# A change to a kernel

A Trainium2 kernel in raw Bass. Each change is traced through the code before it is run; then its result is given, and at the end why.

## The inputs

From the reference program:

~~~python
D_MODEL = 1024
BATCH = 1
SEQ = 256
DEPTH = 2
EPS = 1e-6
ROPE_THETA = 10000.0
BLOCK = 128
MLA_HEADS = 4
MLA_Q_RANK = 256
MLA_KV_RANK = 128
MLA_NOPE = 128
MLA_ROPE = 64
MLA_V = 128
MLA_QK = MLA_NOPE + MLA_ROPE
MLA_WIDTH = MLA_HEADS * MLA_V
SWA_HEADS = 8
SWA_KV_HEADS = 2
SWA_HEAD_DIM = 64
WINDOW = 128
SWA_WIDTH = SWA_HEADS * SWA_HEAD_DIM
MIX_WIDTH = MLA_WIDTH + SWA_WIDTH
IN_SPLITS = (MLA_Q_RANK, MLA_KV_RANK, MLA_ROPE,
             SWA_HEADS * SWA_HEAD_DIM, SWA_KV_HEADS * SWA_HEAD_DIM, SWA_KV_HEADS * SWA_HEAD_DIM)
IN_COLS = sum(IN_SPLITS)
D_FF = 2816
kernel_name = "hybrid_mla_swa_sink_macaron"
_drawn_inputs = setup_inputs
def setup_inputs(seed: int = 0) -> dict:
    key = jax.random.key(seed)
    ks = iter(jax.random.split(key, 32))
    def w(shape, fan_in):
        return jax.random.normal(next(ks), shape, jnp.float32) * (fan_in ** -0.5)
    def gain(shape):
        return 1.0 + 0.02 * jax.random.normal(next(ks), shape, jnp.float32)
    L = DEPTH
    return {
        "x": jax.random.normal(next(ks), (BATCH, SEQ, D_MODEL), jnp.float32),
        "ffn1_norm": gain((L, D_MODEL)),
        "ffn1_w_gate": w((L, D_MODEL, D_FF), D_MODEL),
        "ffn1_w_up": w((L, D_MODEL, D_FF), D_MODEL),
        "ffn1_w_down": w((L, D_FF, D_MODEL), D_FF),
        "mix_norm": gain((L, D_MODEL)),
        "w_in": w((L, D_MODEL, IN_COLS), D_MODEL),
        "mla_q_a_norm": gain((L, MLA_Q_RANK)),
        "mla_w_q_b": w((L, MLA_Q_RANK, MLA_HEADS * MLA_QK), MLA_Q_RANK),
        "mla_kv_a_norm": gain((L, MLA_KV_RANK)),
        "mla_w_kv_b": w((L, MLA_KV_RANK, MLA_HEADS * (MLA_NOPE + MLA_V)), MLA_KV_RANK),
        "mla_q_norm": gain((L, MLA_QK)),
        "mla_k_norm": gain((L, MLA_QK)),
        "swa_q_norm": gain((L, SWA_HEAD_DIM)),
        "swa_k_norm": gain((L, SWA_HEAD_DIM)),
        "swa_sinks": 0.5 * jax.random.normal(next(ks), (L, SWA_HEADS), jnp.float32),
        "mla_out_norm": gain((L, MLA_WIDTH)),
        "swa_out_norm": gain((L, SWA_WIDTH)),
        "w_o": w((L, MIX_WIDTH, D_MODEL), MIX_WIDTH),
        "ffn2_norm": gain((L, D_MODEL)),
        "ffn2_w_gate": w((L, D_MODEL, D_FF), D_MODEL),
        "ffn2_w_up": w((L, D_MODEL, D_FF), D_MODEL),
        "ffn2_w_down": w((L, D_FF, D_MODEL), D_FF),
    }
def setup_inputs(seed=0):
    import zlib
    import numpy as np
    out = dict(_drawn_inputs(seed))
    spreads = {}
    factors = {'ffn1_norm': 4.358,
     'mla_q_a_norm': 6.119,
     'mla_kv_a_norm': 3.104,
     'mla_q_norm': 6.181,
     'mla_k_norm': 6.209,
     'swa_q_norm': 6.41,
     'swa_k_norm': 6.016,
     'swa_sinks': 30.481,
     'mla_out_norm': 11.49,
     'swa_out_norm': 11.419,
     'ffn2_norm': 7.879}
    for name, (base, spread) in spreads.items():
        noise = np.random.default_rng([zlib.crc32(name.encode()), seed]).standard_normal(out[name].shape)
        drawn = base * np.exp(spread * noise) if base else spread * noise
        out[name] = __import__('jax').numpy.asarray(drawn.astype(out[name].dtype))
    for name, factor in factors.items():
        out[name] = (out[name] * factor).astype(out[name].dtype)
    return out
~~~

## The kernel

This version passes the check below. Parts that the changes do not touch are left out, as marked.

~~~python
from contextlib import ExitStack
import concourse.bass as bass
from concourse import mybir
ALU = mybir.AluOpType
ACT = mybir.ActivationFunctionType
AX_X = mybir.AxisListType.X
F32 = mybir.dt.float32
F32R = mybir.dt.float32r
BF16 = mybir.dt.bfloat16
P = 128
D = 1024
SEQ = 256
DEPTH = 2
TB = SEQ // P
KD = D // P
EPS = 1e-6
FF = 2816
GC = 256
NG = FF // GC
QR, KVR = 256, 128
MH, NOPE, ROPE, MV = 4, 128, 64, 128
SH, SKV, SD = 8, 2, 64
MLA_QK = NOPE + ROPE
MLA_SCALE = MLA_QK ** -0.5
SWA_SCALE = SD ** -0.5
# ... lines 26 to 29 left out
FFN_UNITS = 3 * NG
MIX_UNITS = 10
LU = 2 * FFN_UNITS + MIX_UNITS
FFN_AT = (0, FFN_UNITS + MIX_UNITS)
MIX_AT = FFN_UNITS
NORMS = 4
# ... lines 36 to 69 left out
SLOT = unit_slots()
FREED = {u: n + 1 for n, u in enumerate(units_in_freed_order())}
# ... lines 72 to 78 stand in the diff
        def pb(name, shape):
            return ctx.enter_context(nc.psum_tensor(name, shape, F32))
        def sem(name):
            return ctx.enter_context(nc.semaphore(name))
        def heads(ap, n):
            return ap.rearrange("p (n d) -> p n d", n=n)
        raw = sb("raw", [P, RAW, HC])
        whi = sb("whi", [P, UNITS, 2 * HC], F32R)
        wlo = sb("wlo", [P, UNITS, 2 * HC], F32R)
        x = sb("x", [P, TB, D])
# ... lines 89 to 100 stand in the diff
        work = sb("work", [P, 4, 512])
        silu = heads(work[:, 0, :], TB)
        h = heads(work[:, 1, :], TB)
        gate_b, gate_s = work[:, 2, 0:SEQ], work[:, 2, SEQ:512]
        silu_w, up_b = work[:, 3, 0:SEQ], work[:, 3, SEQ:512]
# ... lines 106 to 112 stand in the diff
        kt = sb("kt", [P, 7, TB, P])
        v_mla = sb("v_mla", [P, TB, MH * MV])
        v_swa = sb("v_swa", [P, TB, SKV * SD])
        ident = sb("ident", [P, P])
        ident_b = sb("ident_b", [P, P], BF16)
# ... lines 118 to 126 stand in the diff
        ss_pe = sb("ss_pe", [P, TB, 1])
        ss_m = sb("ss_m", [P, TB, 8])
        rs_m = sb("rs_m", [P, TB, 8])
        top = sb("top", [P, 2, 4])
        shift = sb("shift", [P, 2, 4])
# ... lines 132 to 135 left out
        maxi = sb("maxi", [P, 2, 4])
        UV = [pb(f"UV{t}", [P, 2, 512]) for t in range(TB)]
        A = [pb(f"A{t}", [P, 2, 512]) for t in range(TB)]
        raw_landed = [sem(f"raw_landed{r}") for r in range(RAW)]
        hi_done = sem("hi_done")
        split_done = sem("split_done")
        unit_freed = sem("unit_freed")
        x_loaded = [sem("x_loaded0"), sem("x_loaded1")]
        rope_loaded = sem("rope_loaded")
        gain_loaded = [sem("gain_loaded0"), sem("gain_loaded1")]
        small_loaded = sem("small_loaded")
        const_ready = sem("const_ready")
        pool_step = sem("pool_step")
        x_ready = sem("x_ready")
        ss_ready = sem("ss_ready")
# ... lines 151 to 156 stand in the diff
        silu_done = sem("silu_done")
        h_ready = sem("h_ready")
        block_done = sem("block_done")
        gate_copied = sem("gate_copied")
# ... lines 161 to 166 left out
        h_w_split = sem("h_w_split")
# ... lines 168 to 170 left out
        sum_ready = sem("sum_ready")
# ... lines 172 to 174 left out
        latent_rstd = sem("latent_rstd")
# ... lines 176 to 181 left out
        swa_rstd = sem("swa_rstd")
# ... lines 183 to 186 left out
        mla_rstd = sem("mla_rstd")
# ... lines 188 to 197 left out
        attn_ready = sem("attn_ready")
# ... lines 199 to 209 stand in the diff
            return i * 2 + ((l * 2 + f) * SUBS + (g - 1) * 2 + c + 1)
# ... lines 211 to 213 left out
        def whi_half(unit, half):
            return whi[:, SLOT[unit], half * HC:(half + 1) * HC]
        def wlo_half(unit, half):
            return wlo[:, SLOT[unit], half * HC:(half + 1) * HC]
        def spread(ap, n):
            return ap.unsqueeze(2).to_broadcast([P, ap.shape[1], n])
# ... lines 220 to 230 left out
        def _(sp):
            sp.dma_start(x[:, 0, :], x_in[0:P, :]).then_inc(x_loaded[0], 16)
            with sp.Fori(0, DEPTH * LU * 2 // RAW) as i:
                for r in range(RAW):
                    sp.wait_ge(split_done, i * RAW + (r + 1))
# ... lines 236 to 250 stand in the diff
            pool.memset(ident_b[:], 0.0)
            pool.memset(masks[:], 0.0).then_inc(pool_step, 1)
            pool.wait_ge(pool_step, 1)
# ... lines 254 to 257 left out
                               base=0, pattern=[[1, P]], channel_multiplier=-1)
# ... lines 259 to 299 stand in the diff
                    mla(l, t)
# ... lines 301 to 308 stand in the diff
                n, freed = half_no(unit, half), freed_before(unit)
                act.wait_ge(raw_landed[n % RAW], i * (16 * 6 // RAW) + 16 * (n // RAW + 1))
                if half == 0 and freed:
                    act.wait_ge(unit_freed, i * 3 + freed)
                act.activation(whi_half(unit, half), raw[:, n % RAW, :], ACT.Copy).then_inc(hi_done, 1)
            def attn_squares(l, t, seg):
# ... lines 315 to 335 stand in the diff
            def ht_high(l, f, t):
                act.wait_ge(ht_psum, ffn_no(l, f, t))
                act.activation(ht_hi[:, 0:2, t, :], heads(UV[t][:, 1, 0:GC], 2), ACT.Copy).then_inc(ht_hi_done, 1)
            def gate_copy(l, f, g, c, i=0):
                act.wait_ge(block_done, 2 * sub_no(l, f, g, c, i) - 1)
                act.activation(gate_b, UV[c][:, 0, SEQ:512], ACT.Copy).then_inc(gate_copied, 1)
            def silu_wide(l, f, g, c, i=0):
                act.wait_ge(gate_summed, sub_no(l, f, g, c, i))
                act.activation(silu_w, gate_s, ACT.Silu).then_inc(silu_w_done, 1)
            def up_copy(l, f, g, c, i=0):
                act.wait_ge(block_done, 2 * sub_no(l, f, g, c, i))
                act.activation(up_b, UV[c][:, 1, SEQ:512], ACT.Copy).then_inc(up_copied, 1)
            def h_high(l, f, g, c, i=0):
                act.wait_ge(h_w_ready, sub_no(l, f, g, c, i))
                act.activation(wide_h(g, c)[0], heads(h_w, TB), ACT.Copy).then_inc(h_w_hi_done, 1)
# ... lines 351 to 411 stand in the diff
                    ffn_group(l, f, 3, i)
# ... lines 413 to 418 stand in the diff
                               scale=QR ** -0.5, accum_out=ss_c[:, t, 0:1])
                act.activation(work[:, 1, 384:384 + KVR], A[t][:, 0, QR:QR + KVR], ACT.Square,
                               scale=KVR ** -0.5, accum_out=ss_c[:, t, 1:2])
# ... lines 422 to 425 left out
                act.activation(swa_raw[:, 0:512], A[t][:, 1, :], ACT.Copy)
# ... lines 427 to 435 stand in the diff
                act.activation(act_hi[:, t, 0:3, :], UV[t][:, 1, 0:384], ACT.Copy).then_inc(latent_hi_done, 1)
            def mla_parts(l, t):
                act.wait_ge(mla_done, l * TB + (t + 1))
                for p, src in enumerate([UV[t][:, 0, :], A[t][:, 0, :]]):
                    for c in range(p * MH, (p + 1) * MH):
                        sq = act.activation(squares[:, c * NOPE:(c + 1) * NOPE], src[:, (c % MH) * NOPE:(c % MH + 1) * NOPE],
# ... lines 442 to 471 left out
            def probs_copy(l, t, b):
                w = len(BANKS[t][b][1]) * (t + 1) * P
                act.wait_ge(pt_psum, bank_no(l, t, b) + 1)
                act.activation(probs_t[:, b % 2, 0:w], UV[t][:, 0, 0:w], ACT.Copy).then_inc(pt_ready, 1)
            norm_squares(0, 0, 0)
            act.dma_start(x[:, 1, :], x_in[P:2 * P, :]).then_inc(x_loaded[1], 16)
            for b in range(2):
                split(0, b)
                norm_hi(0, 0, 0, [b])
# ... lines 481 to 494 stand in the diff
                latent_and_window(l, 0)
# ... lines 496 to 542 left out
                norm_hi(l, 3, 0)
# ... lines 544 to 549 stand in the diff
            def split(unit, half, i=0):
                n = half_no(unit, half)
                dve.wait_ge(hi_done, i * 6 + (n + 1))
# ... lines 553 to 566 stand in the diff
                for b in range(2):
                    w = slice(b * 512, (b + 1) * 512)
# ... lines 569 to 578 stand in the diff
                dve.wait_ge(silu_done, ffn_no(l, f, t))
                dve.tensor_tensor(h[:, t, :], silu[:, t, :], UV[t][:, 0, GC:2 * GC], ALU.mult
                                  ).then_inc(h_ready, 1)
            def ht_low(l, f, t):
                dve.wait_ge(ht_hi_done, ffn_no(l, f, t))
                dve.tensor_tensor(ht_lo[:, 0:2, t, :], heads(UV[t][:, 1, 0:GC], 2), ht_hi[:, 0:2, t, :].bitcast(F32),
                                  ALU.subtract).then_inc(ht_ready, 1)
# ... lines 586 to 591 left out
            def wide_product(l, f, g, c, i=0):
                dve.wait_ge(up_summed, sub_no(l, f, g, c, i))
                dve.wait_ge(silu_w_done, sub_no(l, f, g, c, i))
                dve.tensor_tensor(h_w, silu_w, up_s, ALU.mult).then_inc(h_w_ready, 1)
            def h_low(l, f, g, c, i=0):
                dve.wait_ge(h_w_hi_done, sub_no(l, f, g, c, i))
                hi, lo = wide_h(g, c)
                dve.tensor_tensor(lo, heads(h_w, TB), hi.bitcast(F32), ALU.subtract).then_inc(h_w_split, 1)
# ... lines 600 to 640 stand in the diff
                    split(at + 1, 0)
                if f == 1:
# ... lines 643 to 661 stand in the diff
                    ffn_group(l, f, 3, i)
                last_group(l, f)
            def rotate(src, first, n, t, ready):
                dst = heads(qkn[:, first:first + n // 2, :].rearrange("p a b -> p (a b)"), n)
                src, tmp = heads(src, n), heads(rot_tmp[:, 0:n * ROPE], n)
# ... lines 667 to 672 left out
                last = dve.tensor_tensor(dst, dst, tmp, ALU.add)
                if ready:
# ... lines 675 to 681 stand in the diff
                                         sgain[:, SG_KVA:SG_KVA + KVR], ALU.mult, ALU.mult
                                         ).then_inc(latent_ready, 1)
            def window_sums(l, t):
                dve.wait_ge(swa_copied, l * TB + (t + 1))
                flat = work[:].rearrange("p a b -> p (a b)")
                dve.reduce_sum(ss_s[:, t, :], heads(flat[:, 0:640], 10), axis=AX_X).then_inc(swa_ss, 1)
            def window_norm(l, t):
                dve.wait_ge(swa_rstd, l * TB + (t + 1))
# ... lines 690 to 754 left out
            def latent_result(l, t):
# ... lines 756 to 758 left out
                dve.tensor_tensor(heads(attn[:, 0:512], MH), heads(UV[t][:, 1, :], MH),
                                  spread(rden[:, t, 0:MH], MV), ALU.mult).then_inc(attn_ready, 1)
            def window_result(l, t):
# ... lines 762 to 766 left out
                dve.tensor_tensor(heads(attn[:, 512:], SH), heads(UV[t][:, 1, :], SH),
# ... lines 768 to 793 stand in the diff
                dve.wait_ge(rope_loaded, 16)
# ... lines 795 to 839 left out
                norm_lo(l, 3, 0)
                ffn(l, 1)
# ... lines 842 to 849 stand in the diff
                pe.wait_ge(split_done, i * 6 + (RAW + half_no(unit, half) + 1))
            def product(dst, hi, lo, w_hi, w_lo, start, stop, freed=0):
                first = pe.matmul(dst, hi, w_hi, start=start, stop=False, skip_group_check=True)
                if freed:
                    first.then_inc(unit_freed, freed)
                pe.matmul(dst, hi, w_lo, start=False, stop=False, skip_group_check=True)
# ... lines 856 to 865 stand in the diff
                if c % 4 == 0:
                    pe.wait_ge(act_ready, 2 * norm_no(l, k, t) + c // 4 + 1)
            def up_rows(l, f, t, chunks, freed=0):
                unit = l * LU + FFN_AT[f]
                for k in chunks:
                    activations(l, 3 * f, t, k)
                    u, hf = unit + k // 4, k // 2 % 2
                    if t == 0 and k % 2 == 0:
                        half_split(u, hf)
                    w = slice((k % 2) * 512, (k % 2 + 1) * 512)
                    last = product(UV[t][:, 0, :], act_hi[:, t, k, :], act_lo[:, t, k, :],
                                   whi_half(u, hf)[:, w], wlo_half(u, hf)[:, w], k == 0, k == KD - 1,
                                   freed if k == chunks[0] else 0)
                if chunks[-1] == KD - 1:
                    last.then_inc(up_done, 1)
            def transpose_h(l, f, t):
                pe.wait_ge(h_ready, ffn_no(l, f, t))
# ... lines 883 to 902 stand in the diff
                    pe.wait_ge(ht_ready, ffn_no(l, f, t))
                else:
                    pe.wait_ge(h_w_split, sub_no(l, f, g, c, i))
                if t == 0:
                    half_split(unit, c, i)
                hi, lo = wide_h(g, c)
                for n in range(2):
                    w = slice(n * 512, (n + 1) * 512)
# ... lines 911 to 917 stand in the diff
                down(l, f, g - 1, 1, 0, i, freed=1)
                down(l, f, g - 1, 1, 1, i)
                columns(l, f, g, 1, 0, i, freed=1)
                columns(l, f, g, 1, 1, i)
# ... lines 922 to 936 stand in the diff
                down(l, f, 0, 1, 0, freed=1)
# ... lines 938 to 944 left out
                    ffn_step(l, f, 3, i)
                g = NG - 1
                columns(l, f, g, 0, 0)
                columns(l, f, g, 0, 1)
                columns(l, f, g, 1, 0, freed=1)
# ... lines 950 to 963 stand in the diff
                    activations(l, 1, t, k)
                    if t == 0:
                        half_split(u, hf)
                    freed = k == 0 if t == 0 else k % 2 == 0 and k > 0
                    for n in range(2):
                        w = slice(n * 512, (n + 1) * 512)
                        last = product(A[t][:, n, :], act_hi[:, t, k, :], act_lo[:, t, k, :],
                                       whi_half(u, hf)[:, w], wlo_half(u, hf)[:, w], k == 0, k == KD - 1,
                                       freed and n == 0)
                if chunks[-1] == KD - 1:
                    last.then_inc(main_done, 1)
# ... lines 975 to 1053 left out
            def values(l, t, b):
# ... lines 1055 to 1059 left out
                for j, hd in enumerate(hs):
                    for c in range(t + 1):
# ... lines 1062 to 1066 left out
                        last = pe.matmul(dst, probs_t[:, b % 2, (j * (t + 1) + c) * P:(j * (t + 1) + c + 1) * P], v,
                                         start=c == 0, stop=c == t, skip_group_check=True)
                last.then_inc(pv_done, 1)
            def output_chunk(l, t, k):
# ... lines 1071 to 1073 left out
                    half_split(u, hf)
                for n in range(2):
# ... lines 1076 to 1092 stand in the diff
                input_main(l, 1, range(2, 4))
                latent_products(l, 0)
# ... lines 1095 to 1139 left out
def kernel(**inputs):
# ... lines 1141 to 1154 left out
        def down(f, g):
            out.extend(a[f"ffn{f + 1}_w_down"][l][g * GC:(g + 1) * GC].reshape(2, P, HC))
# ... lines 1157 to 1162 left out
        at = np.cumsum([0, QR, KVR, ROPE, SH * SD, SKV * SD, SKV * SD])
        cq, ckv, kpe, qs, ks, vs = (w[:, at[j]:at[j + 1]] for j in range(6))
# ... lines 1165 to 1175 left out
    f32 = np.float32
    stream = np.stack([t for l in range(DEPTH) for t in halves(l)])
# ... lines 1178 to 1183 stand in the diff
    inv = 1.0 / (f32(10000.0) ** (np.arange(0, ROPE, 2, dtype=f32) / f32(ROPE)))
# ... lines 1185 to 1191 stand in the diff
    result = nc.dram_tensor("out", (SEQ, D), F32, kind="ExternalOutput").ap()
# ... lines 1193 to 1195 left out
~~~

## The check

Each version is built for the chip and then run in the instruction-level simulator with its race detector on. The run must end, and the outputs must be finite and agree with the reference within bounds. A version can fail by a data race, a semaphore race, a deadlock, NaN or inf, wrong values, a read of memory that it has not written, or a refusal by the build. The simulator fills memory that was never written with NaN and refuses most reads of bytes that still belong to an earlier tile.

## Change 1, to the kernel above

~~~diff
--- before.py
+++ after.py
@@ -72,7 +72,7 @@
 def freed_before(unit):
     last = [u for u in range(unit) if SLOT[u] == SLOT[unit]]
     return FREED[last[-1]] if last else 0
-def hybrid_trunk(nc, x_in, stream, norm_gains, small_gains, col_gains, rope, out):
+def hybrid_trunk(nc, x_in, stream, norm_gains, mix_cols, small_gains, col_gains, rope, out):
     with ExitStack() as ctx:
         def sb(name, shape, dt=F32):
             return ctx.enter_context(nc.sbuf_tensor(name, shape, dt))
@@ -89,12 +89,15 @@
         acts = sb("acts", [P, 2 * TB, KD, P], F32R)
         act_hi, act_lo = acts[:, 0:TB], acts[:, TB:2 * TB]
         gain = sb("gain", [P, 2, D])
+        mix_gain = sb("mix_gain", [P, DEPTH, KD])
         cs = sb("cs", [P, TB, 2, ROPE])
         xn = sb("xn", [P, D])
         rot = sb("rot", [P, 2 * 640])
         rot_in, rot_tmp = rot[:, 0:640], rot[:, 640:1280]
         attn = sb("attn", [P, D])
         kpe_g = attn[:, D - ROPE:D]
+        kpe = heads(attn[:, 512:512 + TB * ROPE], TB)
+        xg = xn
         swa_raw = xn[:, 384:D]
         ht_hi = sb("ht_hi", [P, 3, TB, P], F32R)
         ht_lo = sb("ht_lo", [P, 3, TB, P], F32R)
@@ -106,7 +109,6 @@
         up_s, h_w = work[:, 0, 0:SEQ], work[:, 1, 0:SEQ]
         probs = work[:, 0:2, :]
         probs_t = work[:, 2:4, :]
-        kpe = sb("kpe", [P, TB, ROPE])
         qkn = sb("qkn", [P, CHUNKS, P])
         squares = qkn[:].rearrange("p a b -> p (a b)")
         qt = sb("qt", [P, TB, 10, P])
@@ -118,9 +120,11 @@
         masks = sb("masks", [P, 2, P], BF16)
         sgain = sb("sgain", [P, SG])
         cgain = sb("cgain", [P, 2])
-        consts = sb("consts", [P, 2, 10])
+        consts = sb("consts", [P, 3, 10])
         sums = sb("sums", [P, 4, TB, 2])
         ss_x, rs_x, ss_c, rs_c = (sums[:, j] for j in range(4))
+        eps_x = sb("eps_x", [P, TB, 10])
+        rs_pe = sb("rs_pe", [P, TB, 1])
         ss_s = sb("ss_s", [P, TB, 10])
         rs_s = sb("rs_s", [P, TB, 10])
         ss_part = sb("ss_part", [P, TB, 12])
@@ -151,6 +155,8 @@
         rstd_ready = sem("rstd_ready")
         xn_ready = sem("xn_ready")
         xt_ready = sem("xt_ready")
+        xg_ready = sem("xg_ready")
+        cols_loaded = sem("cols_loaded")
         act_hi_done = sem("act_hi_done")
         act_ready = sem("act_ready")
         up_done = sem("up_done")
@@ -199,11 +205,15 @@
         stored = sem("stored")
         def norm_no(l, k, t):
             return (l * NORMS + k) * TB + t
-        def sum_no(l, s, t):
-            return (l * 3 + s) * TB + t + 1
-        def x_for(l, k, t):
-            return t + 1 if (l, k) == (0, 0) else TB + (sum_no(l - 1, 2, t) if k == 0 else
-                                                        sum_no(l, {1: 0, 3: 1}[k], t))
+        def xn_no(l, k, t):
+            return ((l * 3 + {0: 0, 2: 1, 3: 2}[k]) * TB + t) * 2
+        def gain_no(l, k):
+            return 2 * l + (k == 2) + 1 if k != 3 else l + 1
+        def sum_no(l, s, t, b):
+            return ((l * 3 + s) * TB + t) * 2 + b + 1
+        def x_for(l, k, t, b):
+            return 2 * t + b + 1 if (l, k) == (0, 0) else 2 * TB + (
+                sum_no(l - 1, 2, t, b) if k == 0 else sum_no(l, {1: 0, 3: 1}[k], t, b))
         def ffn_no(l, f, t):
             return (l * 2 + f) * TB + t + 1
         def sub_no(l, f, g, c, i=0):
@@ -236,15 +246,18 @@
                     sp.dma_start(raw[:, r, :], stream[bass.ds(i * RAW + r, 1)].rearrange("a p n -> (a p) n")
                                  ).then_inc(raw_landed[r], 16)
             for t in range(TB):
-                sp.wait_ge(x_ready, TB + sum_no(DEPTH - 1, 2, t))
-                sp.dma_start(out[t * P:(t + 1) * P, :], x[:, t, :]).then_inc(stored, 16)
-            sp.wait_ge(stored, 16 * TB)
+                for b in range(2):
+                    w = slice(b * 512, (b + 1) * 512)
+                    sp.wait_ge(x_ready, 2 * TB + sum_no(DEPTH - 1, 2, t, b))
+                    sp.dma_start(out[t * P:(t + 1) * P, w], x[:, t, w]).then_inc(stored, 16)
+            sp.wait_ge(stored, 16 * TB * 2)
         @block.gpsimd
         def _(pool):
             def load_gain(l, k):
                 src = norm_gains[l * NORMS + k:l * NORMS + k + 1, :].to_broadcast([P, D])
                 pool.dma_start(gain[:, k % 2, :], src).then_inc(gain_loaded[k % 2], 16)
             load_gain(0, 0)
+            pool.memset(consts[:, 2, :], MLA_QK ** -0.5)
             pool.memset(consts[:, 1, :], EPS)
             pool.memset(consts[:, 0, :], -0.5)
             pool.memset(ident[:], 0.0)
@@ -259,41 +272,51 @@
             pool.affine_select(out=masks[:, 1, :], in_=masks[:, 1, :], compare_op=ALU.is_ge, fill=MASKED,
                                base=0, pattern=[[-1, P]], channel_multiplier=1).then_inc(const_ready, 1)
             steps = [1]
-            def rstd(rs, ms, ready):
-                pool.tensor_tensor(rs, ms, consts[:, 1, 0:ms.shape[1]], ALU.add).then_inc(pool_step, 1)
+            def step(op):
+                op.then_inc(pool_step, 1)
                 steps[0] += 1
                 pool.wait_ge(pool_step, steps[0])
+            def rstd(rs, ms, eps, ready):
+                step(pool.tensor_tensor(rs, ms, eps, ALU.add))
                 pool.tensor_tensor(rs, rs, consts[:, 0, 0:ms.shape[1]], ALU.pow).then_inc(ready, 1)
             def norm_rstd(l, k, t):
-                pool.wait_ge(ss_ready, norm_no(l, k, t) + 1)
-                w = 2 if k == 2 else 1
-                rstd(rs_x[:, t, 0:w], ss_x[:, t, 0:w], rstd_ready)
+                n, rs = 2 * norm_no(l, k, t), rs_x[:, t, 0:1]
+                if k == 2:
+                    pool.wait_ge(ss_ready, n + 2)
+                    rstd(rs_x[:, t, :], ss_x[:, t, :], consts[:, 1, 0:2], rstd_ready)
+                    return
+                pool.wait_ge(ss_ready, n + 1)
+                step(pool.tensor_tensor(rs, ss_x[:, t, 0:1], consts[:, 1, 0:1], ALU.add))
+                pool.wait_ge(ss_ready, n + 2)
+                step(pool.tensor_tensor(rs, rs, ss_x[:, t, 1:2], ALU.add))
+                if k != 1:
+                    pool.tensor_tensor(rs, rs, consts[:, 0, 0:1], ALU.pow).then_inc(rstd_ready, 1)
+                    return
+                step(pool.tensor_tensor(eps_x[:, t, :], rs.to_broadcast([P, 10]), consts[:, 1, :], ALU.mult))
+                step(pool.tensor_tensor(rs, rs, consts[:, 0, 0:1], ALU.pow))
+                pool.tensor_tensor(rs_pe[:, t, :], rs, consts[:, 2, 0:1], ALU.mult).then_inc(rstd_ready, 1)
             def latent(l, t):
                 pool.wait_ge(latent_ss, l * TB + (t + 1))
-                rstd(rs_c[:, t, :], ss_c[:, t, :], latent_rstd)
+                rstd(rs_c[:, t, :], ss_c[:, t, :], eps_x[:, t, 0:2], latent_rstd)
             def window(l, t):
                 pool.wait_ge(swa_ss, l * TB + (t + 1))
-                rstd(rs_s[:, t, :], ss_s[:, t, :], swa_rstd)
+                rstd(rs_s[:, t, :], ss_s[:, t, :], eps_x[:, t, :], swa_rstd)
             def mla(l, t):
                 pool.wait_ge(mla_ss, l * TB + (t + 1))
-                rstd(rs_m[:, t, :], ss_m[:, t, :], mla_rstd)
-            def next_gain(l, k):
-                pool.wait_ge(xn_ready, 2 * norm_no(l, k - 1, 0))
-                load_gain(l, k)
+                rstd(rs_m[:, t, :], ss_m[:, t, :], consts[:, 1, 0:8], mla_rstd)
             for l in range(DEPTH):
                 norm_rstd(l, 0, 0)
                 if l == 0:
                     pool.dma_start(cs[:], rope.rearrange("t p a d -> p t a d")).then_inc(rope_loaded, 16)
-                    load_gain(0, 1)
+                    pool.dma_start(mix_gain[:], mix_cols).then_inc(cols_loaded, 16)
+                    load_gain(0, 3)
                 pool.dma_start(sgain[:], small_gains[l:l + 1, :].to_broadcast([P, SG])).then_inc(small_loaded, 16)
                 pool.dma_start(cgain[:], col_gains[l]).then_inc(small_loaded, 16)
-                if l:
-                    next_gain(l, 1)
                 norm_rstd(l, 0, 1)
-                next_gain(l, 2)
+                pool.wait_ge(xn_ready, xn_no(l, 0, 1) + 2)
+                load_gain(l, 2)
                 norm_rstd(l, 1, 0)
                 norm_rstd(l, 1, 1)
-                next_gain(l, 3)
                 for t in range(TB):
                     latent(l, t)
                     window(l, t)
@@ -301,8 +324,9 @@
                 for k in (2, 3):
                     for t in range(TB):
                         norm_rstd(l, k, t)
-                    if k == 2 and l + 1 < DEPTH:
-                        next_gain(l + 1, 0)
+                    if l + 1 < DEPTH:
+                        pool.wait_ge(xn_ready, xn_no(l, k, 1) + 2)
+                        load_gain(l + 1, 0 if k == 2 else 3)
         @block.scalar
         def _(act):
             def split(unit, half, i=0):
@@ -315,21 +339,26 @@
                 act.wait_ge(attn_ready, l * 4 + (2 * t + seg + 1))
                 sq = act.activation(squares[:, seg * 512:(seg + 1) * 512], attn[:, seg * 512:(seg + 1) * 512],
                                     ACT.Square, scale=(D // 2) ** -0.5, accum_out=ss_x[:, t, seg:seg + 1])
-                if seg == 1:
-                    sq.then_inc(ss_ready, 1)
+                sq.then_inc(ss_ready, 1)
             def norm_squares(l, k, t):
                 if k == 2:
                     for seg in range(2):
                         attn_squares(l, t, seg)
                     return
-                act.wait_ge(x_ready, x_for(l, k, t))
-                act.activation(UV[t][:].rearrange("p a b -> p (a b)"), x[:, t, :], ACT.Square,
-                               scale=D ** -0.5, accum_out=ss_x[:, t, 0:1]).then_inc(ss_ready, 1)
+                for b in range(2):
+                    act.wait_ge(x_ready, x_for(l, k, t, b))
+                    junk = squares[:, t * D + b * 512:t * D + (b + 1) * 512] if k == 1 else UV[t][:, b, :]
+                    act.activation(junk, x[:, t, b * 512:(b + 1) * 512], ACT.Square,
+                                   scale=D ** -0.5, accum_out=ss_x[:, t, b:b + 1]).then_inc(ss_ready, 1)
             def norm_hi(l, k, t, banks=range(2)):
                 for b in banks:
-                    act.wait_ge(xt_ready, 2 * norm_no(l, k, t) + b + 1)
-                    act.activation(act_hi[:, t, 4 * b:4 * b + 4, :], UV[t][:, b, :], ACT.Copy
-                                   ).then_inc(act_hi_done, 1)
+                    src = UV[t][:, b, :]
+                    if k == 1:
+                        act.wait_ge(xg_ready, (l * TB + t) * 2 + b + 1)
+                        src = xg[:, b * 512:(b + 1) * 512]
+                    else:
+                        act.wait_ge(xt_ready, 2 * norm_no(l, k, t) + b + 1)
+                    act.activation(act_hi[:, t, 4 * b:4 * b + 4, :], src, ACT.Copy).then_inc(act_hi_done, 1)
             def silu_block(l, f, t):
                 act.wait_ge(up_done, ffn_no(l, f, t))
                 act.activation(silu[:, t, :], UV[t][:, 0, 0:GC], ACT.Silu).then_inc(silu_done, 1)
@@ -351,61 +380,60 @@
             def ffn_group(l, f, g, i=0):
                 at = l * LU + FFN_AT[f] + 3 * g
                 gate_copy(l, f, g, 0, i)
-                split(at + 2, 0, i)
+                split(at + 3, 0, i)
                 silu_wide(l, f, g, 0, i)
                 up_copy(l, f, g, 0, i)
-                split(at + 2, 1, i)
+                split(at + 3, 1, i)
                 h_high(l, f, g, 0, i)
-                split(at + 3, 0, i)
+                split(at + 4, 0, i)
                 gate_copy(l, f, g, 1, i)
-                split(at + 3, 1, i)
+                split(at + 4, 1, i)
                 silu_wide(l, f, g, 1, i)
                 up_copy(l, f, g, 1, i)
-                split(at + 4, 0, i)
+                split(at + 5, 0, i)
                 h_high(l, f, g, 1, i)
-                split(at + 4, 1, i)
+                split(at + 5, 1, i)
             def last_group(l, f):
                 g, at = NG - 1, l * LU + FFN_AT[f] + 3 * (NG - 1)
                 more = (l, f) != (DEPTH - 1, 1)
                 gate_copy(l, f, g, 0)
-                split(at + 2, 0)
+                if more:
+                    split(at + 3, 0)
                 silu_wide(l, f, g, 0)
                 up_copy(l, f, g, 0)
-                split(at + 2, 1)
+                if more:
+                    split(at + 3, 1)
                 h_high(l, f, g, 0)
-                if more:
-                    split(at + 3, 0)
-                    split(at + 3, 1)
                 gate_copy(l, f, g, 1)
                 if more:
                     split(at + 4, 0)
                 silu_wide(l, f, g, 1)
-                if more:
-                    split(at + 4, 1)
                 up_copy(l, f, g, 1)
                 h_high(l, f, g, 1)
                 if more:
-                    split(at + 5, 0)
-                    split(at + 5, 1)
+                    split(at + 4, 1)
             def ffn(l, f):
                 k, at = 3 * f, l * LU + FFN_AT[f]
                 if (l, f) == (0, 0):
                     split(at + 1, 0)
+                if f == 1 or l == 0:
+                    split(at + 1, 1)
                 norm_squares(l, k, 1)
                 if f == 1 or l == 0:
-                    split(at + 1, 1)
+                    split(at + 2, 0)
                 norm_hi(l, k, 1)
+                silu_block(l, f, 0)
                 if f == 1 or l == 0:
-                    split(at + 2, 0)
                     split(at + 2, 1)
+                ht_high(l, f, 0)
                 split(at + 3, 0)
-                silu_block(l, f, 0)
                 split(at + 3, 1)
-                ht_high(l, f, 0)
+                silu_block(l, f, 1)
                 split(at + 4, 0)
-                silu_block(l, f, 1)
+                ht_high(l, f, 1)
                 split(at + 4, 1)
-                ht_high(l, f, 1)
+                split(at + 5, 0)
+                split(at + 5, 1)
                 ffn_group(l, f, 1)
                 with act.Fori(0, NG - 3, 2) as i:
                     ffn_group(l, f, 2, i)
@@ -413,6 +441,8 @@
                 last_group(l, f)
             def latent_and_window(l, t):
                 act.wait_ge(main_done, l * TB + (t + 1))
+                if t == 0:
+                    act.wait_ge(act_ready, 2 * norm_no(l, 1, 1) + 2)
                 if t == 1:
                     act.wait_ge(swa_used, l * TB + t)
                 act.activation(work[:, 1, 128:128 + QR], A[t][:, 0, 0:QR], ACT.Square,
@@ -427,9 +457,10 @@
                 act.activation(flat[:, 0:512], A[t][:, 1, :], ACT.Square, scale=SD ** -0.5
                                ).then_inc(swa_copied, 1)
                 act.wait_ge(proj_done, l * TB + (t + 1))
-                act.activation(v_swa[:, t, :], UV[t][:, 0, 0:128], ACT.Copy)
-                act.activation(kpe[:, t, :], UV[t][:, 0, 128:192], ACT.Copy)
-                act.activation(work[:, 3, 384:448], UV[t][:, 0, 128:192], ACT.Square, scale=MLA_QK ** -0.5,
+                act.wait_ge(rstd_ready, norm_no(l, 1, t) + 1)
+                act.activation(v_swa[:, t, :], UV[t][:, 0, 0:128], ACT.Copy, scale=rs_x[:, t, 0:1])
+                act.activation(kpe[:, t, :], UV[t][:, 0, 128:192], ACT.Copy, scale=rs_x[:, t, 0:1])
+                act.activation(work[:, 3, 384:448], UV[t][:, 0, 128:192], ACT.Square, scale=rs_pe[:, t, :],
                                accum_out=ss_pe[:, t, :])
             def latent_high(l, t):
                 act.wait_ge(latent_psum, l * TB + (t + 1))
@@ -481,14 +512,16 @@
             for l in range(DEPTH):
                 mix, ffn2 = l * LU + MIX_AT, l * LU + FFN_AT[1]
                 ffn(l, 0)
-                norm_squares(l, 1, 0)
+                split(mix + 2, 0)
+                split(mix + 2, 1)
                 split(mix + 3, 0)
                 norm_hi(l, 1, 0)
+                norm_squares(l, 1, 0)
                 split(mix + 3, 1)
+                split(mix + 4, 0)
+                norm_hi(l, 1, 1)
                 norm_squares(l, 1, 1)
-                split(mix + 4, 0)
                 split(mix + 4, 1)
-                norm_hi(l, 1, 1)
                 split(mix + 5, 0)
                 split(mix + 5, 1)
                 act.wait_ge(small_loaded, l * 32 + 32)
@@ -544,6 +577,8 @@
                 ffn(l, 1)
                 if l + 1 < DEPTH:
                     norm_squares(l + 1, 0, 0)
+                    split((l + 1) * LU + 2, 0)
+                    split((l + 1) * LU + 2, 1)
                     norm_hi(l + 1, 0, 0)
         @block.vector
         def _(dve):
@@ -553,14 +588,15 @@
                 dve.tensor_tensor(wlo_half(unit, half), raw[:, n % RAW, :],
                                   whi_half(unit, half).bitcast(F32), ALU.subtract).then_inc(split_done, 1)
             def add_to_x(l, s, t):
-                dve.wait_ge(sum_ready, sum_no(l, s, t))
-                dve.scalar_tensor_tensor(x[:, t, :], A[t][:].rearrange("p a b -> p (a b)"),
-                                         1.0 if s == 1 else 0.5, x[:, t, :], ALU.mult, ALU.add
-                                         ).then_inc(x_ready, 1)
+                for b in range(2):
+                    w = slice(b * 512, (b + 1) * 512)
+                    dve.wait_ge(sum_ready, sum_no(l, s, t, b))
+                    dve.scalar_tensor_tensor(x[:, t, w], A[t][:, b, :], 1.0 if s == 1 else 0.5, x[:, t, w],
+                                             ALU.mult, ALU.add).then_inc(x_ready, 1)
             def norm_apply(l, k, t):
                 n = norm_no(l, k, t)
                 if t == 0:
-                    dve.wait_ge(gain_loaded[k % 2], 16 * ((l * NORMS + k) // 2 + 1))
+                    dve.wait_ge(gain_loaded[k % 2], 16 * gain_no(l, k))
                 dve.wait_ge(rstd_ready, n + 1)
                 if n:
                     dve.wait_ge(xt_ready, 2 * n)
@@ -569,10 +605,18 @@
                     src, c = (attn[:, w], b) if k == 2 else (x[:, t, w], 0)
                     dve.scalar_tensor_tensor(xn[:, w], src, rs_x[:, t, c:c + 1], gain[:, k % 2, w], ALU.mult,
                                              ALU.mult).then_inc(xn_ready, 1)
+            def mix_norm_gain(l, t):
+                if t == 0:
+                    dve.wait_ge(cols_loaded, 16)
+                for b in range(2):
+                    dve.wait_ge(xt_ready, 2 * norm_no(l, 1, t) + b + 1)
+                    dve.tensor_tensor(heads(xg[:, b * 512:(b + 1) * 512], 4), heads(UV[t][:, b, :], 4),
+                                      spread(mix_gain[:, l, 4 * b:4 * b + 4], P), ALU.mult).then_inc(xg_ready, 1)
             def norm_lo(l, k, t, banks=range(2)):
                 for b in banks:
                     dve.wait_ge(act_hi_done, 2 * norm_no(l, k, t) + b + 1)
-                    dve.tensor_tensor(act_lo[:, t, 4 * b:4 * b + 4, :], heads(UV[t][:, b, :], 4),
+                    src = xg[:, b * 512:(b + 1) * 512] if k == 1 else UV[t][:, b, :]
+                    dve.tensor_tensor(act_lo[:, t, 4 * b:4 * b + 4, :], heads(src, 4),
                                       act_hi[:, t, 4 * b:4 * b + 4, :].bitcast(F32), ALU.subtract
                                       ).then_inc(act_ready, 1)
             def gate_times_up(l, f, t):
@@ -600,41 +644,38 @@
             def ffn_group(l, f, g, i=0):
                 at = l * LU + FFN_AT[f] + 3 * g
                 gate_sum(l, f, g, 0, i)
-                split(at + 2, 0, i)
+                split(at + 3, 0, i)
                 up_sum(l, f, g, 0, i)
-                split(at + 2, 1, i)
+                split(at + 3, 1, i)
                 wide_product(l, f, g, 0, i)
                 h_low(l, f, g, 0, i)
-                split(at + 3, 0, i)
+                split(at + 4, 0, i)
                 gate_sum(l, f, g, 1, i)
-                split(at + 3, 1, i)
+                split(at + 4, 1, i)
                 up_sum(l, f, g, 1, i)
-                split(at + 4, 0, i)
+                split(at + 5, 0, i)
                 wide_product(l, f, g, 1, i)
                 h_low(l, f, g, 1, i)
-                split(at + 4, 1, i)
+                split(at + 5, 1, i)
             def last_group(l, f):
                 g, at = NG - 1, l * LU + FFN_AT[f] + 3 * (NG - 1)
                 more = (l, f) != (DEPTH - 1, 1)
                 gate_sum(l, f, g, 0)
-                split(at + 2, 0)
+                if more:
+                    split(at + 3, 0)
                 up_sum(l, f, g, 0)
-                split(at + 2, 1)
                 wide_product(l, f, g, 0)
                 h_low(l, f, g, 0)
                 if more:
-                    split(at + 3, 0)
                     split(at + 3, 1)
                 gate_sum(l, f, g, 1)
                 if more:
                     split(at + 4, 0)
-                    split(at + 4, 1)
                 up_sum(l, f, g, 1)
                 wide_product(l, f, g, 1)
                 h_low(l, f, g, 1)
                 if more:
-                    split(at + 5, 0)
-                    split(at + 5, 1)
+                    split(at + 4, 1)
             def ffn(l, f):
                 k, at = 3 * f, l * LU + FFN_AT[f]
                 if (l, f) == (0, 0):
@@ -643,19 +684,21 @@
                     add_to_x(l, 1, 1)
                 if f == 1 or l == 0:
                     split(at + 1, 1)
+                    split(at + 2, 0)
                 norm_apply(l, k, 1)
                 norm_lo(l, k, 1)
+                gate_times_up(l, f, 0)
                 if f == 1 or l == 0:
-                    split(at + 2, 0)
                     split(at + 2, 1)
+                ht_low(l, f, 0)
                 split(at + 3, 0)
-                gate_times_up(l, f, 0)
                 split(at + 3, 1)
-                ht_low(l, f, 0)
+                gate_times_up(l, f, 1)
                 split(at + 4, 0)
-                gate_times_up(l, f, 1)
+                ht_low(l, f, 1)
                 split(at + 4, 1)
-                ht_low(l, f, 1)
+                split(at + 5, 0)
+                split(at + 5, 1)
                 ffn_group(l, f, 1)
                 with dve.Fori(0, NG - 3, 2) as i:
                     ffn_group(l, f, 2, i)
@@ -675,7 +718,6 @@
                     last.then_inc(qkn_ready, 1)
             def latent_norm(l, t):
                 dve.wait_ge(latent_rstd, l * TB + (t + 1))
-                dve.wait_ge(xt_ready, 2 * norm_no(l, 2, 0))
                 dve.scalar_tensor_tensor(xn[:, 0:QR], A[t][:, 0, 0:QR], rs_c[:, t, 0:1],
                                          sgain[:, SG_QA:SG_QA + QR], ALU.mult, ALU.mult)
                 dve.scalar_tensor_tensor(xn[:, QR:QR + KVR], A[t][:, 0, QR:QR + KVR], rs_c[:, t, 1:2],
@@ -768,26 +810,28 @@
                                   spread(rden[:, t, MH:], SD), ALU.mult).then_inc(attn_ready, 1)
             dve.memset(top[:], 0.0).then_inc(split_done, RAW)
             dve.wait_ge(x_loaded[0], 16)
-            dve.memset(maxi[:], 0.0).then_inc(x_ready, 1)
+            dve.memset(maxi[:], 0.0).then_inc(x_ready, 2)
             norm_apply(0, 0, 0)
             for b in range(2):
                 split(0, b)
                 norm_lo(0, 0, 0, [b])
             dve.wait_ge(x_loaded[1], 16)
-            dve.memset(shift[:], 0.0).then_inc(x_ready, 1)
+            dve.memset(shift[:], 0.0).then_inc(x_ready, 2)
             for l in range(DEPTH):
                 mix, ffn2 = l * LU + MIX_AT, l * LU + FFN_AT[1]
                 ffn(l, 0)
                 add_to_x(l, 0, 0)
+                split(mix + 2, 0)
+                mix_norm_gain(l, 0)
+                norm_lo(l, 1, 0)
+                split(mix + 2, 1)
+                add_to_x(l, 0, 1)
                 split(mix + 3, 0)
-                norm_apply(l, 1, 0)
-                norm_lo(l, 1, 0)
-                add_to_x(l, 0, 1)
                 split(mix + 3, 1)
+                mix_norm_gain(l, 1)
                 split(mix + 4, 0)
-                norm_apply(l, 1, 1)
+                norm_lo(l, 1, 1)
                 split(mix + 4, 1)
-                norm_lo(l, 1, 1)
                 split(mix + 5, 0)
                 split(mix + 5, 1)
                 dve.wait_ge(small_loaded, l * 32 + 32)
@@ -842,8 +886,11 @@
                 add_to_x(l, 2, 0)
                 if l + 1 < DEPTH:
                     norm_apply(l + 1, 0, 0)
+                    split((l + 1) * LU + 2, 0)
                     norm_lo(l + 1, 0, 0)
                 add_to_x(l, 2, 1)
+                if l + 1 < DEPTH:
+                    split((l + 1) * LU + 2, 1)
         @block.tensor
         def _(pe):
             def half_split(unit, half, i=0):
@@ -856,10 +903,12 @@
                 return pe.matmul(dst, lo, w_hi, start=False, stop=stop, skip_group_check=True)
             def transpose_norm(l, k, t):
                 for c in range(KD):
-                    if c % 4 == 0:
-                        pe.wait_ge(xn_ready, 2 * norm_no(l, k, t) + c // 4 + 1)
-                    last = pe.transpose(UV[t][:, c // 4, (c % 4) * P:(c % 4 + 1) * P], xn[:, c * P:(c + 1) * P],
-                                        ident[:])
+                    if c % 4 == 0 and k == 1:
+                        pe.wait_ge(x_ready, x_for(l, k, t, c // 4))
+                    elif c % 4 == 0:
+                        pe.wait_ge(xn_ready, xn_no(l, k, t) + c // 4 + 1)
+                    src = x[:, t, c * P:(c + 1) * P] if k == 1 else xn[:, c * P:(c + 1) * P]
+                    last = pe.transpose(UV[t][:, c // 4, (c % 4) * P:(c % 4 + 1) * P], src, ident[:])
                     if c % 4 == 3:
                         last.then_inc(xt_ready, 1)
             def activations(l, k, t, c):
@@ -883,20 +932,20 @@
                 for c in range(2):
                     last = pe.transpose(UV[t][:, 1, c * P:(c + 1) * P], h[:, t, c * P:(c + 1) * P], ident[:])
                 last.then_inc(ht_psum, 1)
-            def columns(l, f, g, c, j, i=0, chunks=range(KD), freed=0):
+            def columns(l, f, g, c, j, i=0, freed=0, amid=None):
                 unit = l * LU + FFN_AT[f] + 3 * g + c
-                if chunks[0] == 0:
-                    half_split(unit, j, i)
-                for k in chunks:
-                    w = slice(k * P, (k + 1) * P)
-                    first = pe.matmul(UV[c][:, j, :], whi_half(unit, j)[:, w], acts[:, :, k, :], start=k == 0,
-                                      stop=False, skip_group_check=True)
+                half_split(unit, j, i)
+                for k in range(KD):
+                    last = pe.matmul(UV[c][:, j, :], whi_half(unit, j)[:, k * P:(k + 1) * P], acts[:, :, k, :],
+                                     start=k == 0, stop=False, skip_group_check=True)
                     if k == 0 and freed:
-                        first.then_inc(unit_freed, freed)
-                    last = pe.matmul(UV[c][:, j, 0:SEQ], wlo_half(unit, j)[:, w], act_hi[:, :, k, :], start=False,
-                                     stop=k == KD - 1, skip_group_check=True)
-                if chunks[-1] == KD - 1:
-                    last.then_inc(block_done, 1)
+                        last.then_inc(unit_freed, freed)
+                if amid:
+                    amid()
+                for k in range(KD):
+                    last = pe.matmul(UV[c][:, j, 0:SEQ], wlo_half(unit, j)[:, k * P:(k + 1) * P], act_hi[:, :, k, :],
+                                     start=False, stop=k == KD - 1, skip_group_check=True)
+                last.then_inc(block_done, 1)
             def down(l, f, g, c, t, i=0, freed=0):
                 unit = l * LU + FFN_AT[f] + 3 * g + 2
                 if g == 0:
@@ -911,7 +960,8 @@
                     last = product(A[t][:, n, :], hi[:, t, :], lo[:, t, :],
                                    whi_half(unit, c)[:, w], wlo_half(unit, c)[:, w],
                                    g == 0 and c == 0, g == NG - 1 and c == 1, freed if n == 0 else 0)
-                return last
+                    if g == NG - 1 and c == 1:
+                        last.then_inc(sum_ready, 1)
             def ffn_step(l, f, g, i=0):
                 columns(l, f, g, 0, 0, i)
                 columns(l, f, g, 0, 1, i)
@@ -922,15 +972,13 @@
                 down(l, f, g, 0, 0, i, freed=1)
                 down(l, f, g, 0, 1, i)
             def ffn(l, f):
-                up_rows(l, f, 0, range(0, 6), freed=(l, f) != (0, 0))
+                up_rows(l, f, 0, range(0, 7), freed=(l, f) != (0, 0))
                 transpose_norm(l, 3 * f, 1)
-                up_rows(l, f, 0, range(6, KD))
+                up_rows(l, f, 0, range(7, KD))
                 up_rows(l, f, 1, range(0, 4))
                 transpose_h(l, f, 0)
                 up_rows(l, f, 1, range(4, KD), freed=1)
-                columns(l, f, 1, 0, 0, chunks=range(0, 5), freed=1)
-                transpose_h(l, f, 1)
-                columns(l, f, 1, 0, 0, chunks=range(5, KD))
+                columns(l, f, 1, 0, 0, freed=1, amid=lambda: transpose_h(l, f, 1))
                 down(l, f, 0, 0, 0)
                 down(l, f, 0, 0, 1)
                 columns(l, f, 1, 0, 1)
@@ -950,14 +998,14 @@
                 columns(l, f, g, 1, 1)
                 down(l, f, g - 1, 1, 0, freed=1)
                 down(l, f, g, 0, 0)
-                down(l, f, g, 1, 0).then_inc(sum_ready, 1)
+                down(l, f, g, 1, 0)
                 down(l, f, g - 1, 1, 1)
-                down(l, f, g, 0, 1, freed=1)
                 if f == 0:
                     transpose_norm(l, 1, 0)
-                elif l + 1 < DEPTH:
+                down(l, f, g, 0, 1, freed=1)
+                down(l, f, g, 1, 1)
+                if f == 1 and l + 1 < DEPTH:
                     transpose_norm(l + 1, 0, 0)
-                down(l, f, g, 1, 1).then_inc(sum_ready, 1)
             def input_main(l, t, chunks):
                 for k in chunks:
                     u, hf = l * LU + MIX_AT + k // 2, k % 2
@@ -1076,17 +1124,17 @@
                     w = slice(n * 512, (n + 1) * 512)
                     last = product(A[t][:, n, :], act_hi[:, t, k, :], act_lo[:, t, k, :],
                                    whi_half(u, hf)[:, w], wlo_half(u, hf)[:, w], k == 0, k == KD - 1)
-                if k == KD - 1:
-                    last.then_inc(sum_ready, 1)
-                elif k % 2 and t == 1:
+                    if k == KD - 1:
+                        last.then_inc(sum_ready, 1)
+                if k % 2 and t == 1 and k < KD - 1:
                     last.then_inc(unit_freed, 1)
             pe.wait_ge(const_ready, 1)
             transpose_norm(0, 0, 0)
             for l in range(DEPTH):
                 ffn(l, 0)
-                input_main(l, 0, range(0, 6))
+                input_main(l, 0, range(0, 4))
                 transpose_norm(l, 1, 1)
-                input_main(l, 0, range(6, KD))
+                input_main(l, 0, range(4, KD))
                 input_tail(l, 0)
                 input_main(l, 1, range(0, 2))
                 transpose_latent(l, 0)
@@ -1178,6 +1226,7 @@
     norm_gains = np.stack([g for l in range(DEPTH) for g in (
         a["ffn1_norm"][l], a["mix_norm"][l], np.concatenate([a["mla_out_norm"][l], a["swa_out_norm"][l]]),
         a["ffn2_norm"][l])])
+    mix_cols = np.ascontiguousarray(a["mix_norm"].reshape(DEPTH, KD, P).transpose(2, 0, 1))
     small = np.concatenate([a["mla_q_a_norm"], a["mla_kv_a_norm"], a["swa_q_norm"], a["swa_k_norm"],
                             a["mla_q_norm"][:, NOPE:], a["mla_k_norm"][:, NOPE:], a["swa_sinks"]], 1)
     cols = np.ascontiguousarray(np.stack([a["mla_q_norm"][:, :NOPE], a["mla_k_norm"][:, :NOPE]], 2))
@@ -1185,7 +1234,7 @@
     angle = np.arange(SEQ, dtype=f32)[:, None] * inv[None, :].astype(f32)
     c, s = np.cos(angle).astype(f32), np.sin(angle).astype(f32)
     rope = np.stack([np.concatenate([c, c], 1), np.concatenate([-s, s], 1)], 1).reshape(TB, P, 2, ROPE)
-    arrays = {"x_in": a["x"].reshape(SEQ, D), "stream": stream, "norm_gains": norm_gains, "small_gains": small,
+    arrays = {"x_in": a["x"].reshape(SEQ, D), "stream": stream, "norm_gains": norm_gains, "mix_cols": mix_cols, "small_gains": small,
               "col_gains": cols, "rope": np.ascontiguousarray(rope)}
     nc = bacc.Bacc("TRN2", target_bir_lowering=False, num_devices=1)
     args = [nc.dram_tensor(n, v.shape, F32, kind="ExternalInput").ap() for n, v in arrays.items()]
~~~

### Trace

Step 1. The diff, hunk by hunk.
- Signature: adds `mix_cols`.
- SBUF: adds `mix_gain` and `xg = xn`; `kpe` becomes `attn[:, 512:640]`, its own tensor goes; `consts` gets a third row; adds `eps_x`, `rs_pe`.
- Semaphores: adds `xg_ready`, `cols_loaded`.
- Numbering: `xn_no`, `gain_no`, per-half `sum_no`, `x_for`.
- SP: per-half output stores.
- Pool: new rstd chain for k=1, new gain loads.
- ACT: squares per half, `norm_hi` from `xg`, splits one unit further ahead, scaled copies of v and k_pe.
- DVE: `add_to_x` per half, `mix_norm_gain`, moved splits, one `xt_ready` wait removed.
- PE: k=1 transposes read `x`; `columns` runs the high loop, then `amid`, then the low loop; `sum_ready` per half; transposes moved.
- Host: `mix_cols`.

Step 2. Algebra. The mix projection now gets x*gain without r. For raw y, y*r/sqrt(mean(y²)r²+e) equals y/sqrt(mean(y²)+e/r²), and e/r² = e(ms+e). Pool writes `eps_x` as (ss0+EPS+ss1)*EPS, which is that value, and both `latent` and `window` use it. `v_swa` and `kpe` get `scale=rs_x[:, t, 0:1]`. `ss_pe` squares with `rs_pe` = r*MLA_QK^-0.5. MLA nope parts come from already normalised latents, so the plain EPS in `mla` is right. No output of the projection is left unscaled in the printed lines.

Step 3. Gain layout. `reshape(DEPTH, KD, P).transpose(2, 0, 1)` puts feature c*128+p at [p, l, c]. The transposed chunk c has that feature on partition p, and `spread(mix_gain[:, l, 4*b:4*b+4], P)` has shape [P,4,128]. `mix_gain` is awaited by `cols_loaded` 16, incremented by one DMA. The array order matches the signature.

Step 4. `x_ready`. The memsets give 2 and 2; `x_for(0,0,0,b)`=1,2 and t=1 gives 3,4. For l=0, s=0: `sum_no`=1..4, so waits are 5..8. PE increments `sum_ready` in `down(l,f,10,1,0)` for n=0,1, then in `down(l,f,10,1,1)`; `output_chunk` does so per n. Order t0b0, t0b1, t1b0, t1b1 agrees. The final stores wait 4+sum_no and `stored` reaches 64.

Step 5. `ss_ready`: two per norm, k=2 included since both segments now increment. `xn_ready`: k=0,2,3 give bases 0,4,8, next layer 12, matching ((3l+j)*2+t)*2. Gain slot 0: loads (0,0),(0,2),(1,0),(1,2) need 16,32,48,64; `gain_no` gives 1,2,3,4. Slot 1: 1,2. Each reload waits for the t=1 `xn_ready` of the last user of that slot.

Step 6. Pool operands. `rs.to_broadcast([P, 10])` is [P,1] widened; all operands are in SBUF. Each dependent operation is held by `step`. The old `rs_x` readers are ahead through `x_ready` chains: for k=2 ACT's scaled copies precede the `attn_squares` whose `ss_ready` Pool awaits.

Step 7. `xg` aliasing. Does DVE overwrite `xn` while PE still reads k=0,t=1? `mix_norm_gain` waits `xt_ready` 2*norm_no(l,1,t)+b+1, past those transposes. For t=1, `norm_lo(l,1,0)` already awaited both `act_hi_done`. ACT's `swa_raw` write could hit DVE's `norm_lo(l,1,1)` reads; the new `act.wait_ge(act_ready, 2 * norm_no(l, 1, 1) + 2)` orders it. The removed `xt_ready` wait guarded PE reads of `xn` that no longer exist.

Step 8. UV reuse. `input_tail` writes UV[t], whose last reader is DVE `mix_norm_gain`; `act_ready` of that t comes later. The k=1 transpose into UV[0] comes after `down(10,0,0)`, which awaited `h_w_split`, and after `x_ready`. A[0] is rewritten by `input_main` only after `x_ready` t=0, so `add_to_x` has read it; the transpose of t=1 likewise precedes A[1]. The per-half adds read bank 0 while PE fills bank 1: different banks.

Step 9. `columns`. The start flag is only on k=0 of the high loop over 512 columns; the low loop adds to 0:256. The `amid` transpose goes to UV[1] bank 1, another bank, so its clearing of bits does no harm. UV[1] bank 0 is not touched.

Step 10. Unit order. Group g splits 3g+3..3g+5; `ffn` splits to 5, g=1 gives 6..8, the loop 9..32, `last_group` 33 and 34, i.e. mix+0 and mix+1; then mix+2..5. After f=1 the next base+0,+1, then +2 in the main body. DVE follows the same order. The last FFN stops at 32. Nothing is skipped or doubled.

Step 11. Deadlock through slots. `unit_slots`, `UNITS` and `RAW` are in lines left out. PE frees 30, 31, then (after the k=1 transpose) 29. The transpose waits `add_to_x(l,0,0)`, which DVE reaches after 33 and 34 only. Unit 33's slot can be of 28, 34's of 30, both freed earlier. mix+3 may need 29: its ACT wait comes after 34, and nothing PE needs for freeing 29 depends on it. The earlier code also split mix+3 half 0 before `norm_hi(l,1,0)`, so that order needs no new slot. mix+4 half 0 before `norm_hi(l,1,1)` can need 32, freed at `input_main(l,0)` k=0, whose `act_ready` needs only t=0.

Step 12. Raw ring. At `norm_lo(l,1,0)` DVE has split mix+2 half 0 while ACT must do mix+3 half 0 first, two halves ahead. That needs RAW of at least 2. In the FFN, PE takes k=6 before the t=1 transpose and needs base+1 half 1; DVE splits it before `norm_apply(l,k,1)`. No cycle.

Step 13. `squares[:, t*D...]` reaches 2048 columns of `qkn`, CHUNKS*128. CHUNKS is left out; 10 `qt` and 7 `kt` chunks suggest at least 16. ACT writes this junk before latent work, and DVE's later `qkn` writes follow `latent_rstd`.

Step 14. `kpe` in `attn`. Within t, `kpe_g` is 960:1024, disjoint from 512:640. Would `window_result(l,0)` overwrite kpe of t=1 before use? The DVE order is in lines 795 to 839, left out. Pool runs `mla(l,1)` ahead of `norm_rstd(l,2,0)`, which suits both rotations preceding attention but does not prove it. Across layers, ACT's write comes after `norm_apply(l-1,2,1)` by the x chain.

Step 15. Space falls: 512 bytes leave, about 192 arrive. A [P,1] scale on an ACT copy is an operand form that the engine takes.

Step 16. No printed line yields a fault. The riskiest new access is the `xg`/`swa_raw` share of `xn`, closed by the `act_ready` wait at t=0; the remaining doubt is the `kpe` alias, whose order is not shown, and the hidden slot table. The forecast is a pass.

Verdict before the run: it passes the check (chance of passing: 75 in 100).

### Result

The version failed with a data race.

~~~text
PsumBankConflict: PSUM bank conflict (core 0): PE WRITE(UV1) and the earlier Activation READ(UV1) both use PSUM bank 2, partitions 0-31, and nothing orders them: the earlier instruction is Activation instruction #145 and engine PE is only synchronized with Activation instructions through #144.
Prior Instruction I-485 : ACT Activation wait:S[block_done]>=R[Activation_tmp_482] out=[dt.float32@work_set+1024:[[2048, 128], [1, 256]]] in=[dt.float32@UV1_set+256:[[1024, 128], [1, 256]], 0, 1, 0] func=ActivationFunctionType.Copy  update:S[gate_copied]++1
Current Instruction I-3417 :  PE Matmult wait:S[split_done]>=67 out=[dt.float32@UV1_set:[[1024, 128], [1, 512]]] in=[dt.float32r@acts_set:[[4096, 128], [1024, 4], [1, 128]], dt.float32r@whi_set+2048:[[12288, 128], [1, 128]]] start_tensor_calc=True stop_tensor_calc=False tile_size=(128, 128) tile_position=(0, 0)  update:S[unit_freed]++1
~~~

## Trying a fix

The PE write is `columns(l, f, g, 1, 0, freed=1)` of the tail with g = NG - 1: unit 31, slot 1, hence `whi_set+2048`; `split_done>=67` fits half 62 if RAW is 4, as is likely. The ACT read, #145, is `gate_copy(l, f, g, 1, i)` of group 9. This tail runs `columns` for c=1 before `down(l, f, g - 1, 1, 0, freed=1)`, so only the weight wait guarded UV1. Formerly `split(at + 4, 0, i)` for unit 31 followed that copy on ACT; the renumbered `split(at + 4, 0, i)` precedes it. Half 1 likewise now precedes `up_copy` and `up_sum`, endangering `columns(l, f, g, 1, 1)`. A direct wait on group 9's last `h_w_split` covers all four readers; `ffn_step` already gets it from `down`.

~~~diff
--- before.py
+++ after.py
@@ -995,4 +995,5 @@
                 columns(l, f, g, 0, 0)
                 columns(l, f, g, 0, 1)
+                pe.wait_ge(h_w_split, sub_no(l, f, g - 1, 1))
                 columns(l, f, g, 1, 0, freed=1)
                 columns(l, f, g, 1, 1)
~~~

`h_low` follows `gate_sum`, `up_copy` and `up_sum` through the waits, so its count orders all UV1 readers before both blocks. The count is the one `down` awaits next. The new risk is a deadlock: `h_high` of group 9 follows `split(at + 5, 0, i)`, unit 32, whose slot likely comes from 26 to 28, all freed before the wait. The hidden order around `kpe` could still hold a second fault. Chance of passing: 83 in 100.

The patched version passed the check.

The run confirms that this one wait, placed before `columns(l, f, g, 1, 0, freed=1)`, clears the report; the patched version was not run on a chip. It cures the fault. That it covers "all four readers" rests partly on the left-out bodies of `gate_sum` and `up_sum`, and the slots on left-out lines. It gives up overlapping the two `columns` calls with `wide_product`, `h_high` and `h_low`. Waiting on `up_summed` might suffice.

## Why change 1 failed

A PSUM bank may be rewritten only after its readers are ordered before the write; a weight wait gives that only by its position. Before the change, the split came after the reads on ACT and DVE, so it protected these lines.

On a chip nothing orders the pair either. The Trainium skill's page "PSUM — Partial Sum Buffer" says that such an overlap raises `PSUM_COLLISION` and spoils data. Intervening PE work may hide it in time.

The trace in hindsight. Step 10's count is right, but its check was too narrow. It recounted the units ("Group g splits 3g+3..3g+5") and closed with "Nothing is skipped or doubled", as if a split count only guarded weights. It never asked what the old position of `split(at + 4, 0, i)`, after `up_copy(l, f, g, 1, i)`, also ordered.

Step 8 checked UV reuse only around transposes and `input_tail`, and step 9 only the start flags and the bank of the `amid` transpose. What they state about those places does not reach UV[1] from group 9 into the tail, where the product order differs from `ffn_step`.

Step 16's "No printed line yields a fault" is therefore false. The risk it ranked first, the `xn` share, was not reported, and the patched version passed without touching it.

To carry over. When an instruction that others wait on, such as a weight split, is moved earlier in a software pipeline, list which other accesses, PSUM reads among them, each wait on it used to cover by position, and recheck the prologue and tail separately, where the product order differs from the loop body.
